# A change to a kernel

A Trainium2 kernel in Tile. Each change is traced through the code before it is run; then its result is given, and at the end why.

## The inputs

From the reference program:

~~~python
D_MODEL = 2048
BATCH = 1
SEQ = 256
DEPTH = 1
GRID_W = 64
WIN_H = 8
WIN_W = 16
Q_BLOCK = 128
HEAD_DIM = 128
NA_WIDTH = D_MODEL // 2
NA_HEADS = NA_WIDTH // HEAD_DIM
SSM_WIDTH = D_MODEL // 4
SSM_CH = 16
SSM_GROUPS = SSM_WIDTH // SSM_CH
SSM_STATE = 64
MEM_WIDTH = D_MODEL // 4
MEM_HEADS = 4
MEM_HEAD_DIM = MEM_WIDTH // MEM_HEADS
N_MEM = 256
MIX_WIDTH = NA_WIDTH + SSM_WIDTH + MEM_WIDTH
IN_WIDTH = 3 * NA_WIDTH + SSM_WIDTH + MEM_WIDTH
D_FF = 4 * D_MODEL
EPS = 1e-6
DT_MIN = 1e-3
DT_MAX = 1e-1
LAM_RE_MAX = -1e-4
kernel_name = "hybrid_natten_s5_memory_block"
_first_inputs = setup_inputs
_narrow_inputs = setup_inputs
~~~

The reference program's inputs, by name, type and shape:

~~~text
x: float32 [1, 256, 2048]
mem: float32 [1, 256, 2048]
norm_mix_pre: float32 [1, 2048]
w_in: float32 [1, 2048, 4096]
na_rpb: float32 [1, 8, 15, 31]
ssm_lam_re: float32 [1, 2, 32, 64]
ssm_lam_im: float32 [1, 2, 32, 64]
ssm_log_dt: float32 [1, 2, 32]
ssm_b_re: float32 [1, 2, 32, 64, 16]
ssm_b_im: float32 [1, 2, 32, 64, 16]
ssm_c_re: float32 [1, 2, 32, 16, 64]
ssm_c_im: float32 [1, 2, 32, 16, 64]
ssm_d: float32 [1, 32, 16]
w_glu: float32 [1, 512, 512]
b_glu: float32 [1, 512]
mem_norm: float32 [1, 2048]
w_mem_kv: float32 [1, 2048, 1024]
out_norm_na: float32 [1, 1024]
out_norm_ssm: float32 [1, 512]
out_norm_mem: float32 [1, 512]
w_out: float32 [1, 2048, 2048]
norm_mix_post: float32 [1, 2048]
norm_mlp_pre: float32 [1, 2048]
w_ff1: float32 [1, 2048, 8192]
w_ff2: float32 [1, 8192, 2048]
norm_mlp_post: float32 [1, 2048]
~~~

## The kernel

This version passes the check below. Parts that the changes do not touch are left out, as marked.

~~~python
import math
from contextlib import ExitStack
import numpy as np
import concourse.bass as bass
import concourse.tile as tile
from concourse import mybir
from concourse._compat import with_exitstack
from concourse.masks import make_identity
F32 = mybir.dt.float32
F32R = mybir.dt.float32r
I32 = mybir.dt.int32
AF = mybir.ActivationFunctionType
ALU = mybir.AluOpType
AX = mybir.AxisListType
PSUM = bass.MemoryType.PSUM
S = 256
D = 2048
KT = D // 128
DFF = 4 * D
GRID_W = 64
WIN_H = 8
WIN_W = 16
NAH = 8
MEMH = 4
EPS = 1e-6
LAM_RE_MAX = -1e-4
WSTEP, WROW = 576, 1248
NB = S // 4
LEV = 6
SCALE = 128 ** -0.5
MASKED = -3.0e38
WIN_K = 160
CH = 8
G1 = 6
HALF = DFF // 2 // 128
LASTK = 12
MARGIN = 200.0
LAG = (1200.0, 2600.0, 1600.0)
SH_V = 1e9
SH_G = 500.0
BACK_V, BACK_G, BACK_A, BACK_TREE = 2600.0, 4000.0, 3000.0, 1700.0
WARM0, WARM1 = 7, 10
SUM_LAG = 5000.0
LAM_BACK = 900.0
GLU_AT = 2
V_PRE, V_MEM, V_NA, V_SSM, V_MO, V_POST, V_MLP, V_BGLU, V_D, NV = 0, 16, 32, 40, 44, 48, 64, 80, 84, 88
def plan():
    p = []
    def k_outer(m, cols, rows=KT):
        for k in range(rows):
            p.extend((m, k, c) for c in cols)
    def out_outer(m, cols, ks):
        for c in cols:
            p.extend((m, k, c) for k in ks)
    k_outer("w_in", list(range(24, 28)) + list(range(28, 32)))
    k_outer("w_mem_kv", range(8), KT - 2)
    for cols in (range(4), range(4, 8)):
        for k in range(KT - 2, KT):
            p.extend(("w_mem_kv", k, c) for c in cols)
    for g in range(2):
        k_outer("w_in", range(16 + 4 * g, 20 + 4 * g))
        for h in range(4 * g, 4 * g + 4):
            out_outer("w_in", (h, 8 + h), range(KT))
    for ks in (range(12, 16), range(8), range(8, 12)):
        for o in range(4):
            if o == GLU_AT and len(ks) == 8:
                out_outer("w_glu", range(4), range(4))
            for k in ks:
                p.extend(("w_out", k, c) for c in range(4 * o, 4 * o + 4))
    for h in range(2):
        b = HALF * h
        if h == 0:
            k_outer("w_ff1", range(b, b + G1))
            out_outer("w_ff1", range(b + G1, b + HALF), range(KT))
        else:
            out_outer("w_ff1", range(b, b + HALF), range(KT))
        for o in range(4):
            for k in range(b, b + HALF):
                p.extend(("w_ff2", k, c) for c in range(4 * o, 4 * o + 4))
    assert len(p) % CH == 0
    return p
def stream(mats):
    p = plan()
    out = np.empty((len(p) // CH, 128, CH, 128), np.float32)
    flat = {n: w.reshape(w.shape[0] // 128, 128, w.shape[1] // 128, 128) for n, w in mats.items()}
    for i, (m, k, c) in enumerate(p):
        out[i // CH, :, i % CH, :] = flat[m][k, :, c, :]
    return out.reshape(len(p) // CH, 128, CH * 128)
@with_exitstack
def hybrid_kernel(ctx: ExitStack, tc: tile.TileContext, A: dict, out: bass.AP, dbg=None):
    nc = tc.nc
    ctx.enter_context(tc.manual_schedule())
    mult, add, sub = ALU.mult, ALU.add, ALU.subtract
    clk = dict(V=0.0, G=0.0, A=0.0, E=0.0)
    chain = [None, 0.0]
    def book(e, cost):
        t = max(clk[e], clk["E"])
        if chain[0] is not None and chain[0] != e:
            t = max(t, chain[1])
        clk[e] = t + cost
        if chain[0] is not None:
            chain[:] = [e, t + cost + MARGIN]
    class Engine:
        def __init__(self, e, raw):
            self.e, self.raw = e, raw
        def __getattr__(self, name):
            f = getattr(self.raw, name)
            e = self.e
            def call(o, *a, **kw):
                n = 1
                for d in o.shape[1:]:
                    n *= d
                if e == "E":
                    m = a[0].shape[-1]
                    if name == "transpose":
                        c = 110.0 if n == 128 else 50.0
                    elif a[0].dtype == F32R:
                        c = n * 0.4225
                    else:
                        c = max(n, 128) * 1.69 * (0.31 if m == 32 else 1.0 if m > 64 else 0.27) if n > 4 else 110.0
                elif name == "tensor_reduce":
                    c = 80 + 1.04 * a[0].shape[1] * a[0].shape[2]
                elif e == "A":
                    c = (205 + 0.83 * n + (80 if isinstance(kw.get("scale"), bass.AP) or "bias" in kw else 0)
                         + (186 if "accum_out" in kw else 0))
                elif e == "V":
                    c = (72 if n > 64 else 140) + n * {"tensor_copy": 0.52, "reciprocal": 8.0, "tensor_tensor_scan": 1.04,
                                   "tensor_scalar": 0.76, "memset": 0.3}.get(name, 1.04)
                else:
                    c = 155 + n * {"tensor_scalar": 0.9, "memset": 0.0, "tensor_copy": 1.6}.get(name, 2.1)
                if e == "V" and n > 64 and name == "tensor_tensor" and any(
                        abs(x.ap[-1][0]) >= 4 for x in (o, a[0]) if x.ap[-1][1] > 1):
                    c += 0.9 * n
                book(e, c)
                return f(o, *a, **kw)
            return call
    V, G, ACT, PE = (Engine(e, r) for e, r in zip("VGAE", (nc.vector, nc.gpsimd, nc.scalar, nc.tensor)))
    const = ctx.enter_context(tc.tile_pool(name="const", bufs=1))
    wpool = ctx.enter_context(tc.tile_pool(name="wpool", bufs=3))
    small = ctx.enter_context(tc.tile_pool(name="small", bufs=4))
    ps = ctx.enter_context(tc.tile_pool(name="ps", bufs=1, space=PSUM))
    def acc():
        return ps.tile([128, 512], F32, name="acc", tag="bank", bufs=6)
    def att():
        return ps.tile([128, 512], F32, name="att", tag="bank", bufs=6)
    def big():
        return ps.tile([128, 1024], F32, name="big", tag="big", bufs=1)
    def tt(eng, o, a, b, op):
        eng.tensor_tensor(o, a, b, op=op)
    def stt(o, a, s, b, op0, op1):
        V.scalar_tensor_tensor(o, a, s, b, op0=op0, op1=op1)
    def ts(o, a, s1, op0, s2=None, op1=None, eng=None):
        if op1 is None:
            (eng or V).tensor_scalar(o, a, s1, None, op0=op0)
        else:
            (eng or V).tensor_scalar(o, a, s1, s2, op0=op0, op1=op1)
    def act(o, i, f=AF.Copy, **kw):
        ACT.activation(o, i, f, **kw)
    def split_task(h, l, src, g):
        act(h, src, AF.Copy, scale=g)
        yield
        stt(l, src, g, h.bitcast(F32), mult, sub)
    def split(h, l, src, g):
        act(h, src, AF.Copy, scale=g)
        stt(l, src, g, h.bitcast(F32), mult, sub)
    BD2 = const.tile([128, 2, 6, 128], F32, name="BD2")
    V.memset(BD2.rearrange("p a b c -> p (a b c)"), 0.0)
    BD = BD2[:, 0]
    vecs = const.tile([128, NV], F32, name="vecs")
    nc.scalar.dma_start(vecs, A["vecs"])
    dummy = small.tile([128, 2], F32, name="dummy", bufs=1)
    act(dummy, BD[:, 0, 0:2], AF.Exp)
    lam = const.tile([128, 3, 32], F32, name="lam")
    nc.scalar.dma_start(lam, A["lam"])
    def keep_warm(p, n):
        for _ in range(n):
            PE.matmul(p[:, 0:128], BD[:, 0, :], BD[:, 1, :], start=True, stop=True, skip_group_check=True)
    keep_warm(acc(), WARM0)
    ident = const.tile([128, 128], F32, name="ident")
    make_identity(nc, ident)
    ones = const.tile([128, 2], F32, name="ones")
    G.memset(ones, 1.0)
    mhalf = const.tile([128, 2], F32, name="mhalf")
    G.memset(mhalf, -0.5)
    pmask = const.tile([128, 2], F32, name="pmask")
    V.tensor_reduce(pmask, ident.rearrange("p (a j c) -> p j a c", a=4, j=2), axis=AX.XY, op=add)
    def col(base, i=0):
        return vecs[:, base + i:base + i + 1]
    tasks = []
    BACK = dict(V=BACK_V, G=BACK_G, A=BACK_A, v=BACK_TREE)
    def spawn(gen, pri=1, uses="VA", after=None):
        i = sum(1 for t in tasks if t[0] <= pri)
        tasks.insert(i, [pri, gen, clk[after] + MARGIN + LAG[min(pri, 2)] if after else clk["E"], uses])
        return gen
    def live(gen):
        return any(t[1] is gen for t in tasks)
    def step(t):
        chain[:] = ["", clk["E"]]
        try:
            more = next(t[1])
            t[2] = (clk["E"] if more is True or not chain[0] else
                    chain[1] + (LAG[min(t[0], 2)] if more else LAG[0] if t[0] <= 1 else 0.0))
        except StopIteration:
            tasks[:] = [u for u in tasks if u is not t]
            more = False
        chain[0] = None
        return more is True
    no_tree = [False]
    def tick():
        for t in list(tasks):
            more = t[2] <= clk["E"] and not (no_tree[0] and t[3] == "v")
            while more and all(clk[e.upper()] - clk["E"] < BACK[e] for e in t[3]):
                more = step(t)
    def drain(g, enough=lambda: False):
        while live(g) and not enough():
            me = next(t for t in tasks if t[1] is g)
            was = dict(clk)
            clk["E"] = max(clk["E"], me[2])
            step(me)
            if clk == was:
                for t in list(tasks):
                    if t is not me:
                        step(t)
                if clk == was:
                    clk["E"] += 500.0
    def after(ns):
        t = clk["E"] + ns
        while clk["E"] < t:
            yield
    def wait_for(g):
        while live(g):
            yield
    def done(e):
        t = clk[e] + MARGIN
        while clk["E"] < t:
            yield
    wsrc = A["w"]
    NCHUNK = wsrc.shape[0]
    AHEAD, PREF = 2, 3
# ... lines 240 to 250 left out
    def cuts(c):
        return [0, 256, 512, CH * 128] if c == 0 else [0, CH * 128]
    def w_dma(upto):
        while W.nd <= min(upto, NCHUNK - 1):
            c = W.nd
            for f in before_dma.pop(c, ()):
                f()
            W.raw[c] = wpool.tile([128, CH * 128], F32, name="wraw", tag="wraw", bufs=3)
            for a, b in zip(cuts(c), cuts(c)[1:]):
                nc.sync.dma_start(W.raw[c][:, a:b], wsrc[c][:, a:b])
            W.nd += 1
    def conv_high(c):
        w_dma(c)
        for f in before_conv.pop(c, ()):
            f()
        keep = LASTK // 2 if c >= NCHUNK - LASTK // 2 else 0
        W.con[c] = tuple((hold[0] if keep else wpool).tile([128, CH * 128], F32R, name=n, tag=n, bufs=keep or 3)
                         for n in ("wh", "wl"))
        if c:
            act(W.con[c][0], W.raw[c])
    def conv_low(c):
        h, l = W.con[c]
        r = W.raw.pop(c)
        for a, b in zip(cuts(c), cuts(c)[1:]):
            if c == 0:
                act(h[:, a:b], r[:, a:b])
            tt(V, l[:, a:b], r[:, a:b], h[:, a:b].bitcast(F32), sub)
        W.end[c] = max(clk["A"], clk["V"])
        w_dma(c + PREF)
    def w_conv(upto):
        while W.nv <= min(upto, NCHUNK - 1):
            conv_high(W.nv)
            conv_low(W.nv)
            W.nv += 1
# ... lines 285 to 300 left out
    def mm3(o, wh, wl, xh, xl, start, stop):
        PE.matmul(o, wh, xh, start=start, stop=False, skip_group_check=True)
        PE.matmul(o, wh, xl, start=False, stop=False, skip_group_check=True)
        PE.matmul(o, wl, xh, start=False, stop=stop, skip_group_check=True)
    def mm_tok(o, fh, fl, wh, wl, start, stop):
        PE.matmul(o, fh, wh, start=start, stop=False, skip_group_check=True)
        PE.matmul(o, fh, wl, start=False, stop=False, skip_group_check=True)
        PE.matmul(o, fl, wh, start=False, stop=stop, skip_group_check=True)
    def rms(srcs, inv, name, bank=att, bcast=True, root=None, copy=True):
        v = small.tile([128, 2], F32, name="rv", tag="rv")
# ... lines 311 to 320 left out
        r = const.tile([128, 2], F32, name="rs_" + name)
        (root or rsqrt)(r, v)
        if not copy:
            keep_warm(p, WARM1)
# ... lines 325 to 334 left out
        b = const.tile([128, 256], F32, name="rb_" + name, tag="rb", bufs=3)
# ... lines 336 to 338 left out
    def run(g):
        while True:
            try:
                next(g)
            except StopIteration as e:
                return e.value
    def rsqrt(r, v):
        h = small.tile([128, 2], I32, name="rh", tag="rh")
        y = small.tile([128, 2], F32, name="ry", tag="ry")
        t = small.tile([128, 2], F32, name="rt", tag="rt")
        ts(h, v.bitcast(I32), 1, ALU.logical_shift_right)
        ts(y.bitcast(I32), h, -1.0, mult, 1597463007.0, add)
        ts(v, v, 0.5, mult)
        for i in range(3):
            tt(V, t, y, y, mult)
            stt(t, t, 1.0 if i < 2 else -1.0, v, mult, mult)
            stt(r if i == 2 else y, t, -1.5 if i < 2 else 1.5, y, add, mult)
    def rsqrt_pool(r, v):
        n = v.shape[1]
        y = small.tile([128, 2], F32, name="ry", tag="ry")[:, 0:n]
        t = small.tile([128, 2], F32, name="rt", tag="rt")[:, 0:n]
        tt(G, y, v, mhalf[:, 0:n], ALU.pow)
        tt(V, t, y, y, mult)
        stt(t, t, -0.5, v, mult, mult)
        stt(r, t, 1.5, y, add, mult)
    A1 = ExitStack()
    A2 = ExitStack()
    a1 = A1.enter_context(tc.tile_pool(name="a1", bufs=1, side="left"))
    a2 = A2.enter_context(tc.tile_pool(name="a2", bufs=1, side="right"))
    xH = a1.tile([128, KT, 256], F32R, name="xH", tag="x16", bufs=2)
    xL = a1.tile([128, KT, 256], F32R, name="xL", tag="x16", bufs=2)
    xst, mst = {}, {}
    sums = {}
    def x_in(k0, k1):
        q = k0 // 8
        if q not in xst:
            xst[q] = a2.tile([128, 8, 256], F32, name="xst", tag="AB", bufs=2)
        nc.sync.dma_start(xst[q][:, k0 - 8 * q:k1 - 8 * q, :], A["xT"][:, k0:k1, :])
    def m_in(q):
        mst[q] = a1.tile([128, 4, 256], F32, name="mst", tag="xst", bufs=2)
        nc.sync.dma_start(mst[q], A["memT"][:, 4 * q:4 * q + 4, :])
    def sumsq(name, src, eng=None, **kw):
        if name not in sums:
            sums[name] = a1.tile([128, 256], F32, name="sum_" + name, tag="sums", bufs=2)
            act(sums[name], src, AF.Square, **kw)
            return
        q = a1.tile([128, 256], F32, name="sq", tag="sq", bufs=2)
        act(q, src, AF.Square, **kw)
        tt(G, sums[name], sums[name], q, add)
    def x_prep(k):
        src = xst[k // 8][:, k % 8, :]
        split(xH[:, k, :], xL[:, k, :], src, col(V_PRE, k))
    tokst, part = {}, {}
    TOK = D // 2
    def tok_in(name, i):
        tokst[name, i] = a1.tile([128, TOK], F32, name="tokst", tag="v", bufs=2)
        t, h = i // 2, i % 2
        nc.sync.dma_start(tokst[name, i], A[name][:, t, h * TOK:(h + 1) * TOK])
    def tok_sum(name, i):
        if name not in part:
            part[name] = small.tile([128, 2, 2], F32, name="part_" + name, bufs=1)
        t, h = i // 2, i % 2
        q = tokst.pop((name, i))
        act(q, q, AF.Square, accum_out=part[name][:, t, h:h + 1])
    memS = {}
    def m_prep(k):
        src = mst[k // 4][:, k % 4, :]
        m = a1.tile([128, 2, 256], F32R, name="memS", tag="asb", bufs=4)
        memS[k] = m
        split(m[:, 0, :], m[:, 1, :], src, col(V_MEM, k))
    def at(table, c, f, *a):
        table.setdefault(c, []).append(lambda: f(*a))
    for k in range(KT):
        c = k if k < 2 else 1 + k // 2
# ... lines 413 to 425 left out
    def t32(name):
        return const.tile([128, 32], F32, name=name)
    lr, th, lbr, lbi, cfr, cfi = (t32(n) for n in ("lr", "th", "lbr", "lbi", "cfr", "cfi"))
    pw = a2.tile([128, LEV, 3, 32], F32, name="pw")
    def s32(name):
        return small.tile([128, 32], F32, name=name, tag=name, bufs=1)
    def gs(eng, o, a, s1, op0, s2=None, op1=None):
        if s2 is None and eng is G:
            s2, op1 = 0.0, add
        lam_ops[eng.e].append(lambda: ts(o, a, s1, op0, s2, op1, eng=eng))
    def gt(eng, o, a, b, op):
        lam_ops[eng.e].append(lambda: tt(eng, o, a, b, op))
    def gst(eng, o, a, c, b, op0, op1):
        if eng is V:
            lam_ops["V"].append(lambda: stt(o, a, c, b, op0, op1))
        else:
            u = s32("u")
            gs(G, u, a, c, op0)
            gt(G, o, u, b, op1)
    def horner(eng, p, x, cs):
        gs(eng, p, x, cs[0], mult)
        for c in cs[1:]:
            gst(eng, p, p, c, x, add, mult)
    def nearest(eng, k, x, f):
        gs(eng, k, x, f, mult, 12582912.0, add)
        gs(eng, k, k, -12582912.0, add)
    def minus(eng, r, x, k, parts):
        for i, c in enumerate(parts):
            gst(eng, r, k, -c, x if i == 0 else r, mult, add)
    def exp32(o, x):
        t, n, r = s32("et"), s32("ek"), s32("er")
        ni = small.tile([128, 32], I32, name="eni", tag="eni", bufs=1)
        gs(V, o, x, 88.0, ALU.min, -87.0, ALU.max)
        nearest(V, n, o, 1.4426950408889634)
        minus(V, r, o, n, (0.693359375, -2.12194440054690583e-4))
        gs(V, ni, n, 127.0, add, 8388608.0, mult)
        horner(V, t, r, [1.0 / math.factorial(i) for i in range(7, 0, -1)])
        gst(V, o, t, 1.0, ni.bitcast(F32), add, mult)
    lam_ops = dict(V=[], G=[])
    def lam_list():
        LR, LI, LD = lam[:, 0, :], lam[:, 1, :], lam[:, 2, :]
# ... lines 467 to 470 left out
        gt(V, th, LI, dt, mult)
        lam_ops["V"].append(lambda: spawn(lam_task("G"), 2, "G"))
        gs(V, lr, LR, LAM_RE_MAX, ALU.min)
        gt(V, mag, lr, dt, mult)
# ... lines 475 to 477 left out
        gt(V, den, den, dt, add)
        lam_ops["V"].append(lambda: V.reciprocal(den, den))
        lam_ops["V"].append(lambda: den_done.append(1))
        nearest(G, k, th, 2 / math.pi)
        minus(G, r, th, k, (1.5703125, 4.837512969970703125e-4, math.pi / 2 - 1.5703125 - 4.837512969970703125e-4))
# ... lines 483 to 512 left out
        gt(G, cfi, a, den, mult)
        lam_ops["G"].append(lambda: lam_done.append(1))
        pc, psn = lbr, lbi
        for l in range(-1, LEV):
# ... lines 517 to 524 left out
            pc, psn = a, b
        lam_ops["G"].append(lambda: pw_done.append(1))
    def lam_task(e):
        if e == "V":
            lam_list()
        else:
            yield from until(lambda: den_done)
        for f in lam_ops[e]:
            f()
            while clk[e] > clk["E"] + LAM_BACK:
                yield
    W0, CC, XS = {}, {}, {}
    def bcd(x, u0, n, k):
        return x[:, 8 * u0:8 * (u0 + n)][:, None, :, None].to_broadcast([128, 2, 8 * n, k])
    uT = a2.tile([128, 4, 256], F32, name="uT")
    U4 = a2.tile([128, 16, NB], F32, name="U4")
    loaded = {}
    def load_b(ut):
        W0[ut] = a2.tile([128, 2, 2, 4, 2, 16], F32, name="W0", tag="W0", bufs=2)
        raw = W0[ut].rearrange("p d c q j b -> p (d c q j b)")[:, 0:256]
        nc.sync.dma_start(raw, A["b"][:, ut])
        loaded[ut] = raw, clk["E"] + 6000.0
    def prep_b(ut):
        yield from until(lambda: ut in loaded and clk["E"] > loaded[ut][1])
        raw = loaded[ut][0]
        wf = a2.tile([128, WROW], F32, name="W", tag="W", bufs=1)
        def power(l):
            a, n = (3 - l) * 16, WSTEP + (2 * l - 3) * 16
            return (wf[:, a:a + 2 * n].rearrange("p (d x) -> p d x", d=2)[:, :, 0:512]
                    .rearrange("p d (n l b) -> p d n l b", n=8, l=4)[:, :, :, 0, :])
        par = a2.tile([128, 4, 2, 2, 4], F32, name="par", tag="par", bufs=1)
        for i, x in enumerate((cfr, cfi, lbr, lbi)):
            act(par[:, i], x[:, 8 * ut:8 * ut + 8].rearrange("p (d q) -> p d q", d=2)[:, :, None, :]
                .to_broadcast([128, 2, 2, 4]))
        yield from done("A")
        for l in range(4):
            o = power(l)
            src = power(l - 1) if l else raw.rearrange("p (d n b) -> p d n b", d=2, n=8)
            r_, i_ = (par[:, 2 * min(l, 1) + i].rearrange("p d c q -> p d (c q)")[:, :, :, None]
                      .to_broadcast([128, 2, 8, 16]) for i in range(2))
            t = a2.tile([128, 2, 8, 16], F32, name="pt", tag="pt", bufs=1)
            tt(V, t, src, i_, mult)
            tt(V, o, src, r_, mult)
            tt(V, o[:, :, 0:4], o[:, :, 0:4], t[:, :, 4:8], sub)
            tt(V, o[:, :, 4:8], o[:, :, 4:8], t[:, :, 0:4], add)
            yield True
        yield from done("V")
        for d in range(2):
            act(W0[ut][:, d].rearrange("p c q j b -> p (c q) j b"),
                power(0)[:, d][:, :, None, :].to_broadcast([128, 8, 2, 16]))
        w0_done.add(ut)
        if ut % 2 == 0:
            XS[ut // 2] = a2.tile([128, 2, 16, NB], F32, name="XS", tag="AB", bufs=2)
        yield from done("A")
        for d in range(2):
            wt = a2.tile([128, 2, 4, 64], F32, name="W1T", tag="W1T", bufs=2)
            p = att()
            for n in range(8):
                for j in range(2):
                    h = slice(64 * j, 64 * j + 64)
                    PE.matmul(p[h, 64 * n:64 * n + 64], wf[h, WSTEP * d + 64 * n:WSTEP * d + 64 * n + 64], ident[h, h],
                              start=True, stop=True, skip_group_check=True, tile_position=(64 * j, 64 * j))
            act(wt.rearrange("p c q m -> p (c q m)"), p)
            spawn(incr(ut, d, wt, clk["A"] + MARGIN + LAG[2]), 2, "A")
            yield True
    def incr(ut, d, wt, t0):
        yield from until(lambda: ssm_done and clk["E"] > t0 and (d == 0 or (ut, 0) in xs_part))
        p = att()
        X = p.rearrange("p (c q m) -> p c q m", c=2, q=4)
        for c in range(2):
            for q in range(4):
                for j in range(2):
                    h = slice(64 * j, 64 * j + 64)
                    PE.matmul(X[h, c, q, :], wt[h, c, q, :], U4[h, 4 * ut + q, :], start=True, stop=True,
                              skip_group_check=True, tile_position=(64 * j, 64 * j))
        c0 = 8 * (ut % 2) + 4 * d
        act(XS[ut // 2][:, :, c0:c0 + 4, ::-1 if d else 1], X)
        xs_part.add((ut, d))
        yield
    CCs = [a2.tile([128, 64, 32], F32, name="CC", tag=f"CC{i}") for i in range(2)]
    for t in CCs:
        G.memset(t.rearrange("p n b -> p (n b)"), 0.0)
    def prep_c(ut):
        cw = a2.tile([128, 4, 2, 8, 16], F32, name="Cw", tag="ps" if ut < 2 else "W", bufs=1)
        nc.sync.dma_start(cw[:, 0], A["c"][:, ut])
        yield from after(6000.0)
        act(cw[:, 0, 1], cw[:, 0, 1], AF.Copy, scale=-1.0)
        yield from done("A")
        for l in range(1, 4):
            C, L = cw[:, l - 1], cw[:, l]
            t = a2.tile([128, 2, 8, 16], F32, name="pt", tag="pt", bufs=1)
            tt(V, t, C, bcd(lbi, ut, 1, 16), mult)
            tt(V, L, C, bcd(lbr, ut, 1, 16), mult)
            tt(V, L[:, 0], L[:, 0], t[:, 1], add)
            tt(V, L[:, 1], L[:, 1], t[:, 0], sub)
            yield True
        yield from done("V")
        for j in range(2):
            h = slice(64 * j, 64 * j + 64)
            act(CCs[ut % 2][h, :, 16 * j:16 * j + 16], cw[h].rearrange("p l c q b -> p (l c q) b"))
        CC[ut] = CCs[ut % 2].rearrange("p (l c q) b -> p l c q b", l=4, c=2)
    def k0(ut):
        p = att()
        cc = CC[ut]
        for d in range(2):
# ... lines 630 to 635 left out
        BD = BD2[:, ut % 2]
# ... lines 637 to 643 left out
    def tree(g):
        X = XS[g]
        cols = slice(16 * g, 16 * g + 16)
        for up, l in [(1, l) for l in range(LEV)] + [(0, l) for l in range(LEV - 2, -1, -1)]:
            h = 1 << l
            d0 = 2 * h - 1 if up else 3 * h - 1
            n = len(range(d0, NB, 2 * h))
            dst, src = X[:, :, :, d0::2 * h], X[:, :, :, d0 - h:NB - h:2 * h]
            t = a2.tile([128, 2, 16, NB // 2], F32, name="ps", tag="ps", bufs=1)[:, :, :, 0:n]
            tt(V, t, src[:, ::-1], pw[:, l, 0:2, cols][:, :, :, None].to_broadcast([128, 2, 16, n]), mult)
# ... lines 654 to 660 left out
        yield from done("V")
    yg = U4.rearrange("p (u q) n -> p u (q n)", u=4)
    yHL = {}
    def ssm_out(ut):
        p = att()
        BD = BD2[:, ut % 2]
        for n, (m, i, k, o) in enumerate(((0, 0, 3, 0), (3, 1, 3, 1), (1, 0, 2, 1), (4, 2, 2, 1), (2, 0, 1, 2),
                                          (5, 3, 1, 1))):
            for q in range(4 if k == 1 else 1):
                r, pos = (slice(32 * q, 32 * q + 32), dict(tile_position=(0, 32 * q))) if k == 1 else (slice(0, 128), {})
                PE.matmul(p[r, o * NB:(o + k) * NB], BD[:, m, r], uT[:, ut, i * NB:(i + k) * NB], start=(n == 0),
                          stop=False, skip_group_check=True, **pos)
        H = XS[ut // 2]
        for i in range(4):
            for d in range(2):
                l = (i + 1) % 4 if d == 0 else (4 - i) % 4
                for c in range(2):
                    for q in range(4):
                        h = H[:, c, 8 * (ut % 2) + 4 * d + q, :]
                        if d == 0:
                            o0, h = (1, h[:, 0:NB - 1]) if l else (0, h)
                        else:
                            o0, h = (0, h[:, NB - 2::-1]) if l else (0, h[:, ::-1])
                        n = NB - 1 if l else NB
                        PE.matmul(p[32 * q:32 * q + 32, i * NB + o0:i * NB + o0 + n], CC[ut][:, l, c, 4 * d + q, :],
                                  h, start=False, stop=(i == 3 and d == 1 and c == 1), skip_group_check=True,
                                  tile_position=(0, 32 * q))
        y = uT[:, ut, :]
        t = a2.tile([128, 256], F32, name="gt", tag="gt", bufs=1)
        stt(y, y, col(V_D, ut), p[:, 0:256], mult, add)
# ... lines 691 to 698 left out
        yield
        yield from until(lambda: (3, 1) in xs_part)
        stt(yg[:, ut, :].rearrange("p (c r) -> p r c", c=16), t.rearrange("p (r c) -> p r c", c=16), 1.0,
            y.rearrange("p (r c) -> p r c", c=16), add, mult)
        if dbg:
            dbg(f"y{ut}", y)
        yield
    ssm_done = []
    prepc, k0s, trees, out_done, w0_done, xs_part = (set() for _ in range(6))
    lam_done, pw_done, den_done = [], [], []
    def until(f):
        while not f():
            yield
    def b_task():
        yield from until(lambda: lam_done)
        for ut in range(4):
            yield from prep_b(ut)
    def c_task():
        yield from until(lambda: lam_done)
        for ut in range(4):
            yield from until(lambda: ut < 2 or ut - 2 in out_done and (3, 1) in xs_part)
            yield from prep_c(ut)
            prepc.add(ut)
    def tree_task():
        for g in range(2):
            yield from until(lambda: pw_done and (2 * g + 1, 1) in xs_part and len(prepc) >= 2)
            yield from tree(g)
            trees.add(g)
    def k0_task():
        for ut in range(4):
            yield from until(lambda: ut in prepc and ut in w0_done and (ut < 2 or ut - 2 in out_done))
            yield from done("A")
            yield from after(LAG[2])
            yield from k0(ut)
            k0s.add(ut)
            if ut < 2:
                load_b(ut + 2)
    def ssm_task():
        for ut in range(4):
            yield from until(lambda: ut // 2 in trees and ut in k0s)
            yield from ssm_out(ut)
        yield from ssm_fin()
    def ssm_fin():
        yHL["H"] = a2.tile([128, 4, 256], F32R, name="yH", tag="AB", bufs=2)
        yHL["L"] = a2.tile([128, 4, 256], F32R, name="yL", tag="AB", bufs=2)
        half = const.tile([128, 1], F32, name="half")
        V.memset(half, 0.5)
        for ut in range(4):
            yield from split_task(yHL["H"][:, ut, :], yHL["L"][:, ut, :], yg[:, ut, :], half)
    def att_task(qk, vt, bias, hl, name, gcol):
        q, k = qk[:, 0, :], qk[:, 1, :]
        p = att()
        n = 256 if bias is None else WIN_K
        P = a1.tile([128, 2, 256], F32, name="P", tag="asb", bufs=4)
        if n < 256:
            G.memset(P[:, 0, n:256], 0.0)
        for t in range(2):
            PE.matmul(p[:, t * 256:t * 256 + n], q[:, t * 128:(t + 1) * 128], k[:, t * (256 - n):t * (256 - n) + n],
                      start=True, stop=True, skip_group_check=True)
        if bias is None:
            ts(P.rearrange("p a b -> p (a b)"), p, -SCALE, mult)
        else:
            stt(P[:, :, 0:n], p.rearrange("p (a b) -> p a b", a=2)[:, :, 0:n], -SCALE, bias, mult, sub)
        Pf = P.rearrange("p a b -> p (a b)")
        P = P[:, :, 0:n]
        mn = small.tile([128, 2], F32, name="mn", tag="mn")
        sm = small.tile([128, 2], F32, name="sm", tag="sm")
        V.tensor_reduce(mn, P, axis=AX.X, op=ALU.min)
        for t in range(2):
            act(P[:, t, :], P[:, t, :], AF.Exp, bias=mn[:, t:t + 1], scale=-1.0, accum_out=sm[:, t:t + 1])
        yield
        V.reciprocal(sm, sm)
        yield
        for t in range(2):
            act(P[:, t, :], P[:, t, :], AF.Copy, scale=sm[:, t:t + 1])
        yield PE
        p = att()
        for kt in range(2):
            for t in range(2):
                o, k0 = kt * n + t * 128, t * n + kt * 128
                PE.transpose(p[:, o:o + 128], Pf[:, k0:k0 + 128], ident)
        PT = a1.tile([128, 2, 256], F32, name="PT", tag="asb", bufs=4)
        PT = PT[:, :, 0:n]
        act(PT, p.rearrange("p (a b) -> p a b", a=2)[:, :, 0:n])
        yield PE
        p = att()
        for kt in range(2):
            PE.matmul(p[:, kt * (256 - n):kt * (256 - n) + n], vt[:, kt, :], PT[:, kt, :], start=(kt == 0),
                      stop=(kt == 1), skip_group_check=True)
        if gcol is None:
            act(hl, p[:, 0:256])
        else:
            act(hl[0], p[:, 0:256], AF.Copy, scale=gcol)
        sumsq(name, p[:, 0:256])
        yield
        if gcol is not None:
            stt(hl[1], p[:, 0:256], gcol, hl[0].bitcast(F32), mult, sub)
            yield
    for ut in range(2):
        at(before_dma, 5 + ut, load_b, ut)
    spawn(lam_task("V"), 2, "V")
    spawn(b_task(), 3, "VA")
    spawn(c_task(), 3, "VA")
    spawn(k0_task(), 3, "VA")
    spawn(tree_task(), 4, "v")
    st = spawn(ssm_task(), 5, "GA")
    st_rx = {}
    def rx_task():
        st_rx["t"], st_rx["b"] = yield from rms(part["xt"], 1.0 / D, "x")
    pu = big()
    pq = [att(), att()]
    def g0out(o):
        return pu[:, o * 256:(o + 1) * 256] if o < 4 else pq[(o - 4) // 2][:, (o % 2) * 256:(o % 2) * 256 + 256]
    for k in range(KT):
        if k == 13:
            rx = spawn(rx_task(), pri=1)
        for o in range(8):
            wh, wl = take(1)
            mm3(g0out(o), wh, wl, xH[:, k, :], xL[:, k, :], start=(k == 0 and o % 2 == 0), stop=(k == KT - 1))
    qkm = a1.tile([128, MEMH, 2, 256], F32, name="qkm")
    drain(rx)
    def g0_evac():
        b = st_rx["b"]
        for j in range(2):
            tt(V, qkm[:, 2 * j:2 * j + 2, 0, :], pq[j].rearrange("p (a b) -> p a b", a=2),
               b[:, None, :].to_broadcast([128, 2, 256]), mult)
        yield
        for u in range(4):
            tt(V, uT[:, u].rearrange("p (r c) -> p c r", c=16),
               pu[:, u * 256:(u + 1) * 256].rearrange("p (c r) -> p c r", c=16), b.rearrange("p (c r) -> p c r", c=16),
               mult)
        yield
        for q in range(4):
            for j in range(2):
                for i in range(4):
                    r = 64 * j + 16 * i
                    nc.sync.dma_start(U4[r:r + 16, q:16:4, :],
                                      uT[32 * q + 16 * j:32 * q + 16 * j + 16, :, i * NB:(i + 1) * NB])
        yield from after(6000.0)
        ssm_done.append(1)
        if dbg:
            dbg("uT", uT.rearrange("p a b -> p (a b)"))
        yield
    ge = spawn(g0_evac(), pri=1)
    def rm_task():
        st_rx["mt"], st_rx["mb"] = yield from rms(part["mt"], 1.0 / D, "m")
    pk = [acc(), acc()]
    pv = [acc(), acc()]
    def mem_k(k):
        for o in range(4):
            wh, wl = take(1)
            m = memS[k]
            mm3(pk[o // 2][:, (o % 2) * 256:(o % 2) * 256 + 256], wh, wl, m[:, 0, :], m[:, 1, :],
                start=(k == 0 and o % 2 == 0), stop=(k == KT - 1))
    def mem_v(k):
        wh, wl = take(4)
        m = memS[k]
        for t in range(2):
            s = slice(t * 128, (t + 1) * 128)
            mm_tok(pv[t], m[:, 0, s], m[:, 1, s], wh, wl, start=(k == 0), stop=(k == KT - 1))
    for k in range(KT):
        if k == 10:
            rm = spawn(rm_task(), pri=1)
        if k < KT - 2:
            mem_k(k)
            mem_v(k)
    for f in (mem_k, mem_v):
        for k in range(KT - 2, KT):
            f(k)
    drain(ge)
    drain(rm)
    pool_share[0] = True
    mixm = a1.tile([128, 2, MEMH, 256], F32R, name="mixm", tag="mix")
    yna = a1.tile([128, NAH, 256], F32, name="yna")
    rsX, rbX = st_rx["t"], st_rx["b"]
    memt = []
    vm = a1.tile([128, 2, 512], F32, name="v", tag="v", bufs=2)
    for j in range(2):
        tt(V, qkm[:, 2 * j:2 * j + 2, 1, :], pk[j].rearrange("p (a b) -> p a b", a=2),
           st_rx["mb"][:, None, :].to_broadcast([128, 2, 256]), mult)
    for t in range(2):
        act(vm[:, t, :], pv[t], AF.Copy, scale=st_rx["mt"][:, t:t + 1])
    def mem_task():
        for h in range(MEMH):
            yield from att_task(qkm[:, h], vm[:, :, h * 128:(h + 1) * 128], None, (mixm[:, 0, h, :], mixm[:, 1, h, :]),
                                "mo", col(V_MO, h))
        yield from after(SUM_LAG)
        st_rx["mo"], _ = yield from rms([sums["mo"]], 1.0 / 512, "mo", bcast=False)
    mt = spawn(mem_task(), pri=1, after="V")
    naT = []
    biasT = {}
    def load_bias(h):
        biasT[h] = a1.tile([128, 2, WIN_K], F32, name="bias", tag="xst", bufs=2)
        nc.sync.dma_start(biasT[h], A["bias"][h])
    for g in range(2):
        pv2 = [acc(), acc()]
        for k in range(KT):
            wh, wl = take(4)
            for t in range(2):
                s = slice(t * 128, (t + 1) * 128)
                mm_tok(pv2[t], xH[:, k, s], xL[:, k, s], wh, wl, start=(k == 0), stop=(k == KT - 1))
        vt = a1.tile([128, 2, 512], F32, name="v", tag="v", bufs=2)
        for t in range(2):
            act(vt[:, t, :], pv2[t], AF.Copy, scale=rsX[:, t:t + 1])
        for h in range(4 * g, 4 * g + 4):
            load_bias(h)
            pp = acc()
            for j in range(2):
                for k in range(KT):
                    no_tree[0] = j == 1 and k >= KT - CH
                    wh, wl = take(1)
                    mm3(pp[:, j * 256:(j + 1) * 256], wh, wl, xH[:, k, :], xL[:, k, :], start=(k == 0),
                        stop=(k == KT - 1))
            no_tree[0] = False
            qk = a1.tile([128, 2, 256], F32, name="qk", tag="qk", bufs=2)
            tt(V, qk, pp.rearrange("p (a b) -> p a b", a=2), rbX[:, None, :].to_broadcast([128, 2, 256]), mult)
            hh = h % 4
            naT.append(spawn(att_task(qk, vt[:, :, hh * 128:(hh + 1) * 128], biasT[h], yna[:, h, :], "na", None),
                             pri=1, after="V"))
    drain(mt)
    acc1 = a1.tile([128, 2, D], F32, name="acc1", tag="x16", bufs=2)
    mixn = a1.tile([128, 2, NAH, 256], F32R, name="mixn", tag="x16", bufs=2)
    na_done = set()
    def na_fin():
        for h in range(NAH):
            yield from wait_for(naT[h])
            yield from split_task(mixn[:, 0, h, :], mixn[:, 1, h, :], yna[:, h, :], col(V_NA, h))
            na_done.add(h)
    def na_rms():
        yield from wait_for(nf)
        yield from after(SUM_LAG)
        st_rx["na"], _ = yield from rms([sums["na"]], 1.0 / 1024, "na", bcast=False)
    nf = spawn(na_fin(), pri=1)
    nr = spawn(na_rms(), pri=1)
    def out_group(mh, ml, n, ready=lambda k: None):
        po = [acc(), acc()]
        for k in range(n):
            ready(k)
            wh, wl = take(4)
            for t in range(2):
                s = slice(t * 128, (t + 1) * 128)
                mm_tok(po[t], mh[:, k, s], ml[:, k, s], wh, wl, start=(k == 0), stop=(k == n - 1))
        return po
    def quarter(o):
        return slice(o * 512, (o + 1) * 512)
    for o in range(4):
        po = out_group(mixm[:, 0], mixm[:, 1], 4)
        for t in range(2):
            act(acc1[:, t, quarter(o)], po[t], AF.Copy, scale=st_rx["mo"][:, t:t + 1])
    mixs = {}
    def head(h):
        drain(nf, lambda: h in na_done)
    def glu():
        yH, yL = yHL["H"], yHL["L"]
        pz = [acc(), acc()]
        for o in range(4):
            for k in range(4):
                wh, wl = take(1)
                mm3(pz[o // 2][:, (o % 2) * 256:(o % 2) * 256 + 256], wh, wl, yH[:, k, :], yL[:, k, :],
                    start=(k == 0), stop=(k == 3))
        def fin():
            hb = const.tile([128, 4], F32, name="hb")
            ts(hb, vecs[:, V_BGLU:V_BGLU + 4], 0.5, mult)
            g4 = const.tile([128, 4], F32, name="g4")
            ts(g4, vecs[:, V_SSM:V_SSM + 4], 0.25, mult)
            m = a1.tile([128, 2, 4, 256], F32R, name="mixs", tag="mix")
            mixs["H"], mixs["L"] = m[:, 0], m[:, 1]
            for o in range(4):
                t = a2.tile([128, 256], F32, name="gt", tag="gt", bufs=1)
# ... lines 968 to 974 left out
            if dbg:
                dbg("ys", yg.rearrange("p a b -> p (a b)"))
        return spawn(fin(), pri=0)
    def post1(o, po):
        yield from wait_for(nr)
        for t in range(2):
            a = acc1[:, t, quarter(o)]
            stt(a, po[t], st_rx["na"][:, t:t + 1], a, mult, add)
        yield
    gl = None
    for o in range(4):
# ... lines 986 to 988 left out
        if o == 2:
            drain(nr)
        p1 = spawn(post1(o, out_group(mixn[:, 0], mixn[:, 1], NAH, head)), 1)
    drain(p1)
    drain(gl)
    A2.close()
    X1 = ExitStack()
    x1 = X1.enter_context(tc.tile_pool(name="xp", bufs=1, side="right")).tile([128, 2, D], F32, name="x1")
    def load_x1(o, t):
        nc.sync.dma_start(x1[:, t, quarter(o)], A["xt"][:, t, quarter(o)])
    for i in range(8):
        if i < 2:
# ... lines 1001 to 1004 left out
    s1 = small.tile([128, 2, 4], F32, name="s1", bufs=1)
    gpost = {}
    def load_post(o):
        gpost[o] = a1.tile([128, 512], F32, name="gpost", tag="xst", bufs=2)
        nc.sync.dma_start(gpost[o], A["post"][:, quarter(o)].to_broadcast([128, 512]))
    for o in range(2):
        load_post(o)
    r1, v1 = (small.tile([128, 2], F32, name=n, bufs=1) for n in ("r1", "v1"))
    def evac2(t, c, p):
        a = acc1[:, t, c]
        stt(a, p, st_rx["s"][:, t:t + 1], a, mult, add)
    def square2(t, c, total):
        a = acc1[:, t, c]
        q = a1.tile([128, 512], F32, name="sq2", tag="asb", bufs=4)[:, c.start % 512:(c.stop - 1) % 512 + 1]
        act(q, a, AF.Square, accum_out=total)
    def post2(o, po):
        for t in range(2):
            evac2(t, quarter(o), po[t])
        yield
        for t in range(2):
            square2(t, quarter(o), s1[:, t, o:o + 1])
            a = acc1[:, t, quarter(o)]
            tt(G, a, a, gpost[o], mult)
        if o < 2:
            load_post(o + 2)
        yield
    pt = []
    for o in range(3):
        po = out_group(mixs["H"], mixs["L"], 4)
        pt.append(spawn(post2(o, po), 1))
    W.cap = W.cur + 2
    ws = [take(4) for _ in range(4)]
    sx = small.tile([128, 1], F32, name="sx", bufs=1)
    parts = ((0, slice(1536, 2048), s1[:, 0, 3:4]), (1, slice(1536, 1792), s1[:, 1, 3:4]), (1, slice(1792, 2048), sx))
    pl = []
    for t, c, _ in parts:
# ... lines 1041 to 1043 left out
        for k, (wh, wl) in enumerate(ws):
            mm_tok(p[:, b], mixs["H"][:, k, s], mixs["L"][:, k, s], wh[:, b], wl[:, b], start=(k == 0), stop=(k == 3))
        pl.append(p[:, b])
    for g in pt:
        drain(g)
# ... lines 1049 to 1054 left out
    V.tensor_reduce(v1, s1, axis=AX.X, op=add)
# ... lines 1056 to 1058 left out
    B = ExitStack()
    bp = B.enter_context(tc.tile_pool(name="bp", bufs=1, side="right"))
    hs = bp.tile([128, KT, 2, 256], F32R, name="hs")
    hT = {}
    def x1_part(c):
        for t in range(2):
            if c.stop <= 256:
                stt(x1[:, t, c], acc1[:, t, c], r1[:, t:t + 1], x1[:, t, c], mult, add)
            else:
                if c.start >= 1536:
                    stt(acc1[:, t, c], acc1[:, t, c], r1[:, t:t + 1], gpost[3][:, c.start - 1536:c.stop - 1536], mult, mult)
                else:
                    act(acc1[:, t, c], acc1[:, t, c], AF.Copy, scale=r1[:, t:t + 1])
                tt(G, x1[:, t, c], x1[:, t, c], acc1[:, t, c], add)
    def h_turn(k):
        p = att()
        for t in range(2):
            PE.transpose(p[:, t * 128:(t + 1) * 128], x1[:, t, k * 128:(k + 1) * 128], ident)
        hT[k] = p
    def h_high(k):
        act(hs[:, k, 0, :], hT[k][:, 0:256], AF.Copy, scale=col(V_MLP, k))
    def h_low(k):
        stt(hs[:, k, 1, :], hT[k][:, 0:256], col(V_MLP, k), hs[:, k, 0, :].bitcast(F32), mult, sub)
    def h_prep(k):
        h_turn(k)
        h_high(k)
        h_low(k)
    def ff1(p, wh, wl, k, start, stop):
        PE.matmul(p[:, 0:512], wh, hs[:, k].rearrange("p a b -> p (a b)"), start=start, stop=False,
                  skip_group_check=True)
        PE.matmul(p[:, 256:512], wl, hs[:, k, 0, :], start=False, stop=stop, skip_group_check=True)
# ... lines 1090 to 1106 left out
    for k in range(KT):
# ... lines 1108 to 1110 left out
        for o in range(G1):
            wh, wl = take(1)
            if k == 0:
                PE.matmul(pg[o][:, 0:256], wh, hs[:, k, 0, :], start=True, stop=False, skip_group_check=True)
                low.append((wh, wl))
            else:
                ff1(pg[o], wh, wl, k, False, k == KT - 1)
# ... lines 1118 to 1125 left out
    C = ExitStack()
    cp = C.enter_context(tc.tile_pool(name="cp", bufs=1, side="left"))
    fH = cp.tile([128, HALF, 256], F32R, name="fH", tag="fH")
    fL = cp.tile([128, HALF, 256], F32R, name="fL", tag="fL")
    facc = cp.tile([128, 2, D], F32, name="facc")
    g3t = {}
    def load_g3(o):
        g3t[o] = cp.tile([128, 512], F32, name="g3", tag="g3", bufs=2)
        nc.sync.dma_start(g3t[o], A["g3"][:, o * 512:(o + 1) * 512].to_broadcast([128, 512]))
    fs = small.tile([128, 2, 4], F32, name="fs", bufs=1)
    def f_evac(p, o):
        r, f = (cp.tile([128, 512], F32, name=n, tag=n, bufs=2)[:, 0:256] for n in ("fr", "ff"))
        act(r, p[:, 0:256])
        tt(V, r, r, p[:, 256:512], add)
        stt(f, r, 0.0, r, ALU.max, mult)
        yield
        act(fH[:, o, :], f)
        tt(V, fL[:, o, :], f, fH[:, o, :].bitcast(F32), sub)
    def g1_evac():
        for o in range(G1):
            yield from f_evac(pg[o], o)
            yield
    s3 = small.tile([128, 2, 4], F32, name="s3", bufs=1)
    def x1_task():
        for o in range(4):
            for t in range(2):
                q = cp.tile([128, 512], F32, name="ff", tag="ff", bufs=2)
                act(q, x1[:, t, quarter(o)], AF.Square, accum_out=s3[:, t, o:o + 1])
            yield
        V.tensor_reduce(vb, s3, axis=AX.X, op=add)
        ts(vb, vb, 1.0 / D, mult, EPS, add)
        rsqrt_pool(rt, vb)
    rt, r22, r24, vb, v, y, tn, r = (small.tile([128, 2], F32, name=n, bufs=1)
                                 for n in ("rt2", "r22", "r24", "vb", "fv", "fy", "ft", "fr2"))
    def fin_pre():
        load_g3(3)
        tt(V, r22, rt, rt, mult)
        stt(r24, r22, 1.0 / D, r22, mult, mult)
        V.tensor_reduce(vb, fs[:, :, 0:3], axis=AX.X, op=add)
        tt(V, vb, vb, r24, mult)
        ts(vb, vb, EPS, add)
    def fin(t, p):
        s = slice(t, t + 1)
        f, q = (cp.tile([128, 512], F32, name=n, tag=n, bufs=2) for n in ("fr", "ff"))
# ... lines 1170 to 1177 left out
        for o in range(4):
            c = slice(o * 512, (o + 1) * 512)
            stt(facc[:, t, c], facc[:, t, c] if o < 3 else f, r[:, s], x1[:, t, c], mult, add)
            nc.sync.dma_start(out[t, :, c], facc[:, t, c])
    fe = []
    ge = spawn(g1_evac(), 2)
    for half in range(2):
        o0 = G1 if half == 0 else 0
        for o in range(o0, HALF):
# ... lines 1187 to 1191 left out
            for k in range(KT):
                wh, wl = take(1)
                ff1(pp, wh, wl, k, k == 0, k == KT - 1)
            fe.append(spawn(f_evac(pp, o), 1))
        drain(fe[-1])
        if half == 0:
            xt = spawn(x1_task(), 3, "VA")
        else:
            drain(xt)
            B.close()
            E = ExitStack()
            hold.append(E.enter_context(tc.tile_pool(name="hp", bufs=1, side="right")))
        for o in range(4):
# ... lines 1205 to 1212 left out
            held = {}
            s0, s1 = o < 3 or half == 0, o < 3 or half == 1
            for k in range(HALF):
                wh, wl = take(4)
# ... lines 1217 to 1230 left out
            if o < 3:
                for t in range(2):
                    if half == 0:
                        act(facc[:, t, c], po[t])
                    else:
                        tt(V, facc[:, t, c], po[t], facc[:, t, c], add)
                        q = cp.tile([128, 512], F32, name="ff", tag="ff", bufs=2)
                        act(q, facc[:, t, c], AF.Square, accum_out=fs[:, t, o:o + 1])
                        tt(G, facc[:, t, c], facc[:, t, c], g3t[o][:, :], mult)
        if half == 0:
            fH = cp.tile([128, HALF, 256], F32R, name="fH", tag="fH")
            fL = cp.tile([128, HALF, 256], F32R, name="fL", tag="fL")
# ... lines 1243 to 1245 left out
PERM = np.arange(S).reshape(4, 16, 4).transpose(1, 2, 0).reshape(S)
assert GRID_W == 64
def arrange(inputs):
    I = {k: np.asarray(v) for k, v in inputs.items()}
    f = lambda n: I[n][0]
    def fmajor(a):
        return np.ascontiguousarray(a.T.reshape(KT, 128, a.shape[0]).transpose(1, 0, 2))
    def cols(v):
        return v.reshape(-1, 128).T
    A = {}
# ... lines 1256 to 1265 left out
    def per_state(v):
        return v.reshape(2, 4, 4, 2, 64).transpose(3, 4, 1, 0, 2).reshape(128, 32)
# ... lines 1268 to 1270 left out
    def blocks(re, im, axis):
        return np.stack([a.reshape(2, 4, 4, 2, 64, 16).transpose(3, 4, 1, 0, 2, 5).reshape(128, 4, 2, 4, 16)
                         for a in (re, im)], axis=axis)
# ... lines 1274 to 1292 left out
def kernel(**inputs):
# ... lines 1294 to 1297 left out
    A = {k[3:-5]: nc.dram_tensor(k, v.shape, mybir.dt.from_np(v.dtype), kind="ExternalInput").ap()
         for k, v in arrays.items()}
    out = nc.dram_tensor("out_0_dram", (2, 128, D), F32, kind="ExternalOutput").ap()
# ... lines 1301 to 1308 left out
~~~

## The check

Each version is built for the chip and then run in the instruction-level simulator with its race detector on. The run must end, and the outputs must be finite and agree with the reference within bounds. A version can fail by a data race, a semaphore race, a deadlock, NaN or inf, wrong values, a read of memory that it has not written, or a refusal by the build. The simulator fills memory that was never written with NaN and refuses most reads of bytes that still belong to an earlier tile. Tile gives a tile its slot at its first write; tiles of one tag take their slots in the order in which the code first writes them, while other ready work may be reordered; a deadlock over slots is found when the kernel is built.

## Change 1, to the kernel above

~~~diff
--- before.py
+++ after.py
@@ -40,6 +40,7 @@
 SH_G = 500.0
 BACK_V, BACK_G, BACK_A, BACK_TREE = 2600.0, 4000.0, 3000.0, 1700.0
 WARM0, WARM1 = 7, 10
+SHIFT_LAG = 14000.0
 SUM_LAG = 5000.0
 LAM_BACK = 900.0
 GLU_AT = 2
@@ -139,6 +140,7 @@
     wpool = ctx.enter_context(tc.tile_pool(name="wpool", bufs=3))
     small = ctx.enter_context(tc.tile_pool(name="small", bufs=4))
     ps = ctx.enter_context(tc.tile_pool(name="ps", bufs=1, space=PSUM))
+    dram = ctx.enter_context(tc.tile_pool(name="dram", bufs=1, space=bass.MemoryType.DRAM))
     def acc():
         return ps.tile([128, 512], F32, name="acc", tag="bank", bufs=6)
     def att():
@@ -828,13 +830,15 @@
                pu[:, u * 256:(u + 1) * 256].rearrange("p (c r) -> p c r", c=16), b.rearrange("p (c r) -> p c r", c=16),
                mult)
         yield
+        ud = dram.tile([128, 16, NB], F32, name="ud")
         for q in range(4):
             for j in range(2):
-                for i in range(4):
-                    r = 64 * j + 16 * i
-                    nc.sync.dma_start(U4[r:r + 16, q:16:4, :],
-                                      uT[32 * q + 16 * j:32 * q + 16 * j + 16, :, i * NB:(i + 1) * NB])
-        yield from after(6000.0)
+                r = 32 * q + 16 * j
+                nc.sync.dma_start(ud[64 * j:64 * j + 64, q:16:4, :].rearrange("(i b) u n -> b u i n", i=4),
+                                  uT[r:r + 16].rearrange("p u (i n) -> p u i n", i=4))
+                yield from after(1300.0)
+        nc.sync.dma_start(U4, ud)
+        yield from after(SHIFT_LAG)
         ssm_done.append(1)
         if dbg:
             dbg("uT", uT.rearrange("p a b -> p (a b)"))
@@ -914,7 +918,7 @@
             tt(V, qk, pp.rearrange("p (a b) -> p a b", a=2), rbX[:, None, :].to_broadcast([128, 2, 256]), mult)
             hh = h % 4
             naT.append(spawn(att_task(qk, vt[:, :, hh * 128:(hh + 1) * 128], biasT[h], yna[:, h, :], "na", None),
-                             pri=1, after="V"))
+                             pri=1 if h < 6 else 0, after="V"))
     drain(mt)
     acc1 = a1.tile([128, 2, D], F32, name="acc1", tag="x16", bufs=2)
     mixn = a1.tile([128, 2, NAH, 256], F32R, name="mixn", tag="x16", bufs=2)
~~~

### Trace

1. Hunks in order.
 - Hunk 1 adds `SHIFT_LAG = 14000.0`, a number for the emission-time model.
 - Hunk 2 opens the pool `dram`, bufs=1, in DRAM. It takes no SBUF, PSUM or written semaphore.
 - Hunk 3 is in `g0_evac`. The 32 DMAs from `uT` to `U4` become 8 DMAs from `uT` to a DRAM tile `ud` [128,16,64], spaced by `after(1300.0)`, then one DMA `U4 <- ud`. The lag before `ssm_done` becomes 14000.
 - Hunk 4 gives the attention tasks of heads 6 and 7 `pri=0`; tags `asb`, `qk`, `xst`, `bank` and the sum `na` are reached in a possibly different order.

2. Shapes of the new DMAs. `ud[64*j:64*j+64, q:16:4, :]` is [64,4,64]. Split as `(i b) u n -> b u i n` with i=4 it becomes [16,4,4,64], with element steps 1024, 256, 16384 and 1. The source `uT[r:r+16]` is [16,4,256], viewed as [16,4,4,64]. The shapes agree.

3. Is the value map unchanged?
 - Old: `U4[64j+16i+b, q+4u, n] = uT[32q+16j+b, u, 64i+n]`.
 - New: row 64j+16i+b of `ud`, column q+4u, gets the same element.
 - First trip q=0,j=0: `uT` partitions 0..15 go to `ud` rows 0..63, columns 0,4,8,12. Middle trip q=2,j=0: partitions 64..79 go to rows 0..63, columns 2,6,10,14. Last trip q=3,j=1: partitions 112..127 go to rows 64..127, columns 3,7,11,15.
 - Together 8 × 64 × 4 × 64 = 131072 elements, which is 128 × 16 × 64. Every byte of `ud` is written once, so `nc.sync.dma_start(U4, ud)` reads no unwritten byte.

4. Is the partition-stepping pattern legal? The Trainium skill's page on DMA warns that a later dim of an SBUF-side pattern must not step partitions. Here the later dim that steps whole rows is `i`, with step 16384, and it lies in `ud`, which is DRAM. On the SBUF side dim 0 is 16 partitions and the steps 256, 64 and 1 stay in a 1024-element row. The second DMA has plain partition order on `U4`. Innermost runs of 64 floats are contiguous on both sides. The destination has four dims, of which only the first two merge, while the source merges to two. Whether the builder splits or accepts that is not printed; the Trainium skill gives the ISA operand layout as 4-D.

5. Is `U4 <- ud` ordered after the eight writes? Queue order is no order: the Trainium skill's page on DMA says a DMA that reads what an earlier one wrote needs the earlier one's completion semaphore, even on one queue. `ud` is a pool tile, and Tile records read-after-write dependencies on tile accesses and emits the waits, so the last DMA waits for all eight. `after(1300.0)` is only emission pacing and carries no ordering. The same tracking orders the `incr` matmuls after the `U4` DMA, and `stt(y, y, col(V_D, ut), ...)`, which overwrites `uT`, after the DMAs that read it.

6. Can the wait on `nc.sync` close a cycle? The last DMA holds the weight DMAs written after it. It waits for eight DMAs issued earlier, which wait for the four `uT` evacuations on V, emitted before them. Those wait for the `pu` matmuls, whose weights were requested earlier. All edges point backwards in the written order. `ud` is allocated once, so bufs=1 never has to recycle.

7. Does the later `ssm_done` upset a tag?
 - `incr` waits on `ssm_done`, and `prep_b` makes `wt` of tag `W1T`, bufs=2, twice per `ut`, without waiting for `incr`. If `prep_b(1)` wrote its first `wt` (the third) before `incr(0,0)` was written, ACT would wait for a PE read written after it, while PE waits for weights converted by ACT. That is a deadlock candidate.
 - Old lag after the evacuation: 6000. New: 8 × 1300 + 14000 = 24400, about 18.4 µs more.
 - Group 0 costs 128 × 3 × 256 × 0.4225, about 41.5 µs, and the memory group about the same. `ssm_done` therefore moves from the first half of the memory group to near its end, likely around `drain(ge)`.

8. When does the third `wt` come? `b_task` starts only after `lam_done`, reached through the V list, then `den_done`, then the G list. Each list yields whenever `clk[e] > clk["E"] + LAM_BACK`, and V also carries about 1.1 µs of weight split plus row splits per 2.6 µs of group 0. This makes the list slow, but its length is partly left out (`lam_list`). One `prep_b` costs about 4.4 µs of V, plus `done("A")` and `done("V")` waits and ACT work on a well-filled ACT. The third `wt` thus follows the first by roughly 10 µs or more. The printed lines cannot place `lam_done` to that precision, so the suspicion stays open as a risk and not a finding. The two `wt` of `ut` 0 fit the two slots whatever the lag.

9. Other tags behind `ssm_done`. `XS` of tag `AB` is first written in `incr`, after `xst` was read. `XS[0]` precedes `XS[1]`, because `load_b(2)` waits for `k0(0)` and the `incr` tasks keep their spawn order at pri 2. The tree waits for `(2 * g + 1, 1) in xs_part`, so it moves later with the data. `c_task` for `ut` 2 waits for `out_done` and `(3, 1) in xs_part`, so tag `W` is not reused early by it.

10. Heads 6 and 7 at `pri=0`. `spawn` places them before pri 1 tasks and uses LAG[0] = 1200 for the start and for `yield PE`, instead of 2600.
 - Tag `asb`: each task holds `P` and then `PT`, four slots in all. A head's matmuls take 2 × 16 × 325 ns, about 10.4 µs, and a task lasts around that, so head 5 is near its end when 6 starts. Shorter lags make 6 and 7 end sooner.
 - `qk` and `bias`: head 6 reuses the slots of head 4, read in that task's first step one whole head earlier.
 - `sums["na"]` already exists, so only the order of additions could change. `na_fin` still waits on `naT[h]` in order.

11. Weighing. The addressing is exact, `ud` is fully written, and the new read is ordered by Tile's tracking of the pool tile. The riskiest new access is `nc.sync.dma_start(U4, ud)`; it is closed by `ud = dram.tile(...)` being tracked. What remains is a possible slot deadlock on `W1T` if `lam_done` comes early, and a possible builder limit on the four-dim pattern; neither follows from the printed lines. The forecast is that the version passes, with moderate confidence.

Verdict before the run: it passes the check (chance of passing: 64 in 100).

### Result

The version deadlocked.

~~~text
DeadlockException: Deadlock detected!
Tile att_1550 (needed by I-1551, InstMatmult from kernel.py::136) is waiting for a slot of tag 'bank' of pool 'ps' (bufs=6); all of that tag's slots are held by acc_851, acc_852, acc_853, acc_854, att_1505, att_1524.
Tile W1T_1504 (needed by I-1522, InstActivation from kernel.py::136) is waiting for a slot of tag 'W1T' (without tag= or offset=, a tile's tag is its name) of pool 'a2' (bufs=2); all of that tag's slots are held by W1T_1206, W1T_1225.
Tile W0_1575 (needed by I-1576, InstDMACopy from kernel.py::547) is waiting for a slot of tag 'W0' (without tag= or offset=, a tile's tag is its name) of pool 'a2' (bufs=2); all of that tag's slots are held by W0_166, W0_240.
If the tiles on a line above must be live at the same time, raise bufs= for their tag or give some of them another tag.
  line 1305, in kernel: with tile.TileContext(nc) as tc:
~~~

## Trying a fix

Step 7 found it: W1T_1504 is the third `wt`, while W1T_1206 and W1T_1225 await `incr` behind the later `ssm_done`; the `bank` and `W0` lines follow from it. `prep_b` must await the slot's previous `incr` before writing `wt`.

~~~diff
--- before.py
+++ after.py
@@ -580,4 +580,5 @@
         yield from done("A")
         for d in range(2):
+            yield from until(lambda: ut == 0 or (ut - 1, d) in xs_part)
             wt = a2.tile([128, 2, 4, 64], F32, name="W1T", tag="W1T", bufs=2)
             p = att()
~~~

Each `wt` from `ut` 1 on is written after `incr(ut - 1, d)` has read its slot's previous tile. The wait precedes `att()`, so no bank is held. `w0_done` is already set, so `k0` and `load_b` continue, and `incr` needs nothing from the waiting task. The state-space work moves later, which may expose an ordering in a left-out line or a fault in the new DMAs; passing is likely. Chance of passing: 82 in 100.

The patched version passed the check.

The run confirms that gating each later `wt` on the previous `incr` of the same `d` clears the deadlock for the check; it was not run on a chip. It cures the fault, and all of change 1 stays. Two slots already make the copy into each later `wt` wait for that `incr`; the gate also holds back the transposes before the copy, which need only a bank. Priority 0 for heads 6 and 7 was not tested alone.

## Why change 1 failed

The rule that decides the case: a tile's last reader must not depend, through its engine's order or through another slot, on work that waits for that tile's slot. It comes from Tile's slots, which are given at the first write and freed only by the uses of the earlier tile.

Before change 1 no line enforced this for `W1T`. The kernel relied on the earlier `ssm_done`, set after `after(6000.0)`, to let the `incr` tasks be written in time.

On a chip. The build stops while the instructions are being ordered, so no program exists and nothing reaches a chip.

The trace in hindsight. Step 7 named the right tag and the right cycle. Step 8 then left it as "a risk and not a finding", and step 11 forecast a pass. The spacing it leaned on, "roughly 10 µs or more", is a lower bound below the 18.4 µs that step 7 had just added, so it assured no margin. `lam_list` is partly left out, so the exact moment could not be placed, but the printed code showed no gate between `prep_b(1)` and `incr(0, 0)`, only elapsed time.

Step 7 closed the cycle through the weights; the message shows it also through `bank`, since a blocked copy keeps its source bank. No step counted the six banks with `pk` and `pv` open.

Step 4's open doubt over the four-dim pattern is settled for the check: the patched version keeps that DMA.

To carry over. When a change delays the flag that lets a tile's only reader be written, check whether the producer is gated on that reader or merely happens to run later. Count the producer's writes before the flag against `bufs`, and the PSUM banks its blocked copies keep.
